# A change to a kernel

A Trainium2 kernel in raw Bass. Each change is traced through the code before it is run; then its result is given, and at the end why.

## The inputs

From the reference program:

~~~python
D_MODEL = 1024
BATCH = 1
SEQ = 128
DEPTH = 4
DEC_BATCH = 1
DEC_SEQ = 128
PAST_LEN = 128
GRID_W = 64
N_MIXERS = 3
N_POOL_LAYERS = (DEPTH + 2) // 3
N_ATTN_LAYERS = (DEPTH + 1) // 3
N_FOURIER_LAYERS = DEPTH // 3
POOL_WINDOWS = (2, 4, 8, 16)
POOL_GROUPS = 4
POOL_CH = D_MODEL // POOL_GROUPS
HEAD_DIM = 64
N_HEADS = D_MODEL // HEAD_DIM
WIN_ROWS = 8
WIN_COLS = 16
FOURIER_GROUPS = 4
N_EXPERTS = 16
N_EXPERT_GROUPS = 4
EXPERTS_PER_GROUP = N_EXPERTS // N_EXPERT_GROUPS
TOP_K = 2
D_EXPERT = 512
EPS = 1e-6
ATTN_SCALE = HEAD_DIM ** -0.5
kernel_name = 'hybrid_pool_natten_fourier_moe_dit_step'
_drawn_inputs = setup_inputs
def setup_inputs(seed: int = 0) -> dict:
    key = jax.random.key(seed)
    kk = jax.random.split(key, 24)
    D = D_MODEL
    def nrm(k, shape, s):
        return jax.random.normal(k, shape, jnp.float32) * s
    return {
        'x_prompt': nrm(kk[0], (BATCH, SEQ, D), 1.0),
        'x_sample': nrm(kk[1], (DEC_BATCH, DEC_SEQ, D), 1.0),
        'cache_k': nrm(kk[2], (DEC_BATCH, N_ATTN_LAYERS, PAST_LEN, N_HEADS, HEAD_DIM), 1.0),
        'cache_v': nrm(kk[3], (DEC_BATCH, N_ATTN_LAYERS, PAST_LEN, N_HEADS, HEAD_DIM), 1.0),
        'c': nrm(kk[4], (DEC_BATCH, D), 1.0),
        'c_ctx': nrm(kk[5], (D,), 1.0),
        'ada_w': nrm(kk[6], (DEPTH, D, 6 * D), 0.5 * D ** -0.5),
        'ada_b': nrm(kk[7], (DEPTH, 6 * D), 0.01),
        'norm1_g': 1.0 + nrm(kk[8], (DEPTH, D), 0.1),
        'norm2_g': 1.0 + nrm(kk[9], (DEPTH, D), 0.1),
        'pool_w': nrm(kk[10], (N_POOL_LAYERS, POOL_GROUPS, POOL_CH, POOL_CH), POOL_CH ** -0.5),
        'pool_scale': 1.0 + nrm(kk[11], (N_POOL_LAYERS, D), 0.1),
        'attn_wqkv': nrm(kk[12], (N_ATTN_LAYERS, D, 3 * D), D ** -0.5),
        'attn_wo': nrm(kk[13], (N_ATTN_LAYERS, D, D), D ** -0.5),
        'attn_rpb': nrm(kk[14], (N_ATTN_LAYERS, N_HEADS, 2 * WIN_ROWS - 1, 2 * WIN_COLS - 1), 0.1),
        'fourier_w': nrm(kk[15], (N_FOURIER_LAYERS, D, D), D ** -0.5),
        'router_w': nrm(kk[16], (D, N_EXPERTS), D ** -0.5),
        'router_b': nrm(kk[17], (N_EXPERTS,), 0.01),
        'moe_w_gate': nrm(kk[18], (DEPTH, N_EXPERTS, D, D_EXPERT), D ** -0.5),
        'moe_w_up': nrm(kk[19], (DEPTH, N_EXPERTS, D, D_EXPERT), D ** -0.5),
        'moe_w_down': nrm(kk[20], (DEPTH, N_EXPERTS, D_EXPERT, D), D_EXPERT ** -0.5),
        'final_norm_g': 1.0 + nrm(kk[21], (D,), 0.1),
    }
def setup_inputs(seed=0):
    import zlib
    import numpy as np
    out = dict(_drawn_inputs(seed))
    spreads = {}
    factors = {}
    for name, (base, spread) in spreads.items():
        noise = np.random.default_rng([zlib.crc32(name.encode()), seed]).standard_normal(out[name].shape)
        drawn = base * np.exp(spread * noise) if base else spread * noise
        out[name] = __import__('jax').numpy.asarray(drawn.astype(out[name].dtype))
    for name, factor in factors.items():
        out[name] = (out[name] * factor).astype(out[name].dtype)
    return out
~~~

## The kernel

This version passes the check below. Parts that the changes do not touch are left out, as marked.

~~~python
from contextlib import ExitStack
import numpy as np
import concourse.bass as bass
from concourse import mybir
F32 = mybir.dt.float32
F32R = mybir.dt.float32r
I32 = mybir.dt.int32
ALU = mybir.AluOpType
ACT = mybir.ActivationFunctionType
AX_X = mybir.AxisListType.X
P = 128
D = 1024
DB = D // P
SEQ = 128
NSEQ = 2
T = NSEQ * SEQ
DEPTH = 4
HEADS = 16
HD = 64
PAIRS = HEADS // 2
E = 16
GROUP = 4
NG = E // GROUP
F = 512
FB = F // P
SLOTS = 64
MAX_ROUNDS = T // SLOTS
EPS = 1e-6
SCALE = HD ** -0.5
GRID_W = 64
# ... lines 31 to 33 left out
HALF = D // 2
# ... lines 35 to 58 left out
LAYER_UNITS = NG * NU
PEELED = 3
EARLY = [{7: "rows"}] + [{1: "gates", 2: "turned", 7: "rows"}] * (DEPTH - 1)
LATE = [{44: "spare", 54: "channels", 64: "x"}] + [
    {34: "behind", 44: "spare", 54: "channels", 64: "x"}] * (DEPTH - 1)
SIDES = [{**EARLY[l], **LATE[l]} for l in range(DEPTH)]
SIDES_BEFORE = [sum(len(of) for of in SIDES[:l]) for l in range(DEPTH + 1)]
# ... lines 66 to 70 left out
for _l in range(DEPTH):
# ... lines 72 to 81 left out
for _l in range(DEPTH):
# ... lines 83 to 85 left out
B_GU, B_T, B_Y, B_G, B_ACC = 0, 1, 2, 3, 4
# ... lines 87 to 89 left out
ACTS = 3
GATES_W = 2 * GROUP
TURNED_W = SEQ + GATES_W
HT_BANKS = [[0, 1, 2, B_ACC + 2], [B_ACC, B_ACC + 1, B_ACC + 2, B_ACC + 3]]
# ... lines 94 to 100 stand in the diff
GROWN_BY = {3 * l + c: 2 * l + c for l in range(DEPTH) for c in (1, 2)}
C_IDENT, C_TRI, C_ONES, C_IOTA, C_SEL = 0, 128, 256, 384, 512
C_LIMITS, C_BEFORE, C_THRESH, C_PARTS, C_END = 1024, 1027, 1043, 1083, 1099
VALS = NSEQ * NG + NSEQ
def host_constants():
    i = np.arange(P)
    base = np.zeros((P, C_END), np.float32)
# ... lines 108 to 110 left out
    base[:, C_IOTA:C_IOTA + P] = (i % SLOTS)[None, :]
# ... lines 112 to 117 left out
    base[:, C_LIMITS:C_LIMITS + 3] = SLOTS * np.arange(1, 4)[None, :]
    j = np.arange(GROUP)
    base[:, C_BEFORE:C_BEFORE + 16] = (j[None, :] < j[:, None]).reshape(1, 16)
    base[:, C_THRESH:C_THRESH + 4 * VALS] = np.concatenate([np.tile(j - 1, NSEQ * NG), np.tile(j - 2, NSEQ)])[None, :]
# ... lines 122 to 141 left out
    both = np.concatenate([np.cos(wc), np.sin(wc)], axis=1) / 16.0
# ... lines 143 to 148 left out
def build(nc, x_prompt, x_sample, cache_k, cache_v, c, c_ctx, ada_w, ada_b, norm1_g, norm2_g, pool_w,
          pool_scale, attn_wqkv, attn_wo, attn_rpb, fourier_w, router_w, router_b, moe_w_gate, moe_w_up,
          moe_w_down, final_norm_g, k_base, k_pool, k_attn, k_four,
          y_prompt, y_sample, new_cache_k, new_cache_v):
    ctx = ExitStack()
    with ctx:
        def sb(name, shape, dt=F32, stack=ctx):
            return stack.enter_context(nc.sbuf_tensor(name, shape, dt))
        def sem(name):
            return ctx.enter_context(nc.semaphore(name))
        x = sb("x", [P, NSEQ, D])
        ring = sb("ring", [P, RING, UNIT])
        const = sb("const", [P, C_END])
        mods = sb("mods", [P, DEPTH, 6 * DB, NSEQ])
        amul = sb("amul", [P, DEPTH, 2, DB, NSEQ])
# ... lines 164 to 167 left out
        gb = sb("gb", [P, NSEQ, D])
        bias = gb.rearrange("p s (h k) -> p (s h) k", k=P)
        y = gb[:, 0, :].rearrange("p (s d) -> p s d", s=NSEQ)
        acts = gb[:, 1, 0:ACTS * FB * SLOTS].rearrange("p (a j c) -> p a j c", a=ACTS, j=FB)
        g2x = sb("g2x", [P, NSEQ, HALF])
# ... lines 173 to 176 left out
        ss = sb("ss", [P, NSEQ])
        ms = sb("ms", [P, NSEQ])
        rt = sb("rt", [P, NSEQ])
        rs = sb("rs", [P, NSEQ])
# ... lines 181 to 187 stand in the diff
        r_by = sb("r_by", [P, 2, VALS, GROUP])
        r_pair = r_by[:, :, :, :].rearrange("p i n e -> p (i n e)")[:, 0:NSEQ * NG * 6].rearrange("p (n i) -> p n i", i=6)
        mstat = r_ge[:, 0:2, 0:12].rearrange("p a (i n) -> p a i n", i=3)
        r_top = sb("r_top", [P, VALS, GROUP])
# ... lines 192 to 194 left out
        r_pm = sb("r_pm", [P, NSEQ, NG, GROUP])
        r_cnt = sb("r_cnt", [P, 8])
        gslot = sb("gslot", [P, GROUP])
        spare = sb("spare", [P, UNIT])
        gpair = sb("gpair", [P, GROUP, 2])
# ... lines 200 to 203 left out
        iota = const[:, C_IOTA:C_IOTA + SLOTS]
        limits = const[:, C_LIMITS:C_LIMITS + 3]
        before = const[:, C_BEFORE:C_BEFORE + 16]
        thresh = const[:, C_THRESH:C_THRESH + 4 * VALS].rearrange("p (n e) -> p n e", e=GROUP)
        parts = const[:, C_PARTS:C_PARTS + E]
        cond = vecs[:, 0:16]
        with ExitStack() as moe:
            hT = sb("hT", [P, DB, T], F32, moe)
            xh = sb("xh", [P, NSEQ, D], F32, moe)
            h_hi = sb("h_hi", [P, NSEQ, D], F32R, moe)
            h_lo = sb("h_lo", [P, NSEQ, D], F32R, moe)
            xg = sb("xg", [P, DB, GROUP, SLOTS], F32, moe)
            onehot = sb("onehot", [P, NSEQ, GROUP, P], F32R, moe)
            onehotT = sb("onehotT", [P, GROUP * NSEQ, TURNED_W], F32R, moe)
            gu = sb("gu", [P, FB, P], F32, moe)
            sg = sb("sg", [P, FB, SLOTS], F32, moe)
            sb("moe_end", [P, FB, SLOTS], F32, moe)
        with ExitStack() as moe2:
            sb("moe2_hT", [P, DB, T], F32, moe2)
            y_hi = sb("y_hi", [P, NSEQ, HALF], F32R, moe2)
            y_lo = sb("y_lo", [P, NSEQ, HALF], F32R, moe2)
        with ExitStack() as at:
# ... lines 226 to 230 left out
            vtok = sb("vtok", [P, NSEQ, D], F32, at)
# ... lines 232 to 251 left out
        with ExitStack() as last:
            sb("last_experts", [P, 13 * D + 64], F32, last)
            gain = sb("gain", [P, D], F32, last)
# ... lines 255 to 276 left out
        ps = ctx.enter_context(nc.psum_tensor("ps", [P, 8, 512], F32))
        bias_dram = nc.dram_tensor("bias_rows", [3, P, HEADS], F32, kind="Internal").ap()
# ... lines 279 to 302 left out
        s_sq = sem("s_sq")
        s_ms = sem("s_ms")
        s_rt = sem("s_rt")
        s_rs = sem("s_rs")
# ... lines 307 to 315 left out
        s_kc = sem("s_kc")
# ... lines 317 to 361 left out
        s_yf = sem("s_yf")
# ... lines 363 to 367 left out
        s_guc = sem("s_guc")
        s_turn = sem("s_turn")
        s_silu = sem("s_silu")
        s_prod = sem("s_prod")
# ... lines 372 to 377 stand in the diff
        Q0, K0, CK_TURNS, K_TURN0, V0, Q1A, Q1B, K1A, K1B, V1A, K_TURN1, V1B = 0, 2, 4, 6, 7, 9, 10, 11, 12, 13, 14, 15
        JOBS = "adad" + "aaa" + "ad" + "adad" + "aad"
        JOB_BANK = [0, 4, 5, 6, 7, 0, 4] + [5, 4] * 4 + [5]
        CLOSES = {Q0 + 1: 0, K0 + 1: 2, V0 + 1: 4, Q1B: 1, K1B: 3, V1B: 5}
# ... lines 382 to 384 left out
        SUM_BANKS = [0, 1, 2, B_ACC + 2]
        SPECTRUM_BANKS = [4, 5, 7, 6]
        COS, SIN = SEQ // 2 + 1, SEQ // 2 - 1
        SINES_AT = 2 * NSEQ * COS
# ... lines 389 to 392 left out
        def _(sp):
            def load(at, src):
                sp.dma_start(ring[:, at % RING, :], src).then_inc(s_slot[at % RING], 16)
            def load_wide(at, src):
                sp.dma_start(ring[:, at % RING, :].rearrange("p (b n) -> p b n", n=512), src).then_inc(s_slot[at % RING], 16)
            def room(at, l, base):
                if at >= RING:
                    sp.wait_ge(s_used, used(USE_OF[at - RING], l, base))
            def before_experts(l, base):
                for n, (kind, a, b) in enumerate(BEFORE_EXPERTS[l]):
# ... lines 403 to 407 left out
                    elif kind == "pool":
                        sp.dma_start(ring[:, at % RING, :].rearrange("p (g b d) -> p g b d", g=4, b=2),
# ... lines 410 to 416 left out
            def load_side(v, l):
                kind, e, h = GROUP_UNITS[v % NU]
                side = SIDES[l][v]
                sp.dma_start(sides[side], half(kind, l, v // NU * GROUP + e, h)).then_inc(s_side[side], 16)
            def load_late(l):
# ... lines 422 to 425 left out
                sp.wait_ge(s_lg, l + 1)
                load_side(7, l)
                sp.wait_ge(s_tok, 4 * (l + 1))
                load_side(at["channels"], l)
                sp.wait_ge(s_x_held, l + 1)
                load_side(at["x"], l)
            def first_round(l, base):
                n = 0
                for v in range(LAYER_UNITS):
                    if v in SIDES[l]:
                        continue
                    if n == AHEAD_OF_SIDES and l > 0:
                        sp.wait_ge(s_xr, 4 * (l + 1))
                        sp.wait_ge(s_kv, 32)
# ... lines 440 to 446 left out
                    load(at, half(kind, l, v // NU * GROUP + e, h))
                    n += 1
            def group(l, base, k):
                it = sp.snap(base + k)
                e0 = sp.snap((k & (NG - 1)) * GROUP)
                for v, (kind, e, h) in enumerate(GROUP_UNITS):
                    u = EXPERTS_AT[l] + v
                    sp.wait_ge(s_used, used(u - RING, l, it))
                    sp.sem_inc(s_issue, 1)
                    load(place(u + PEELED * NU, l), half(kind, l, e0 + e, h))
            base = 0
            for l in range(DEPTH):
                before_experts(l, base)
                first_round(l, base)
                sp.wait_ge(s_rounds, l + 1)
                n = sp.value_load(rounds[0:1, l:l + 1], min_val=1, max_val=MAX_ROUNDS)
                with sp.If(n > 1):
# ... lines 464 to 474 stand in the diff
            def ada_bias(t):
                if t >= 2:
                    pool.wait_ge(s_rows, t - 1)
# ... lines 478 to 495 left out
            pool.dma_start(kpool[:, :, :].rearrange("p g t -> p (g t)"), k_pool).then_inc(s_kc, 16)
# ... lines 497 to 507 left out
            for r in range(2):
                for kr in range(2):
                    src = bass.AP(tensor=bias_dram.tensor, offset=((kr - r + 1) * P + 1) * HEADS,
                                  ap=[[HEADS, GRID_W], [1, GRID_W * HEADS]])
                    pool.dma_start(braw[r * GRID_W:(r + 1) * GRID_W, kr, :, :].rearrange("p k h -> p (k h)"), src).then_inc(s_bias, 16)
# ... lines 513 to 521 left out
            pool.dma_start(kfour[:, :], k_four).then_inc(s_kc, 16)
# ... lines 523 to 526 left out
            pool.dma_start(kpool[:, :, :].rearrange("p g t -> p (g t)"), k_pool).then_inc(s_kc, 16)
            pool.wait_ge(s_behind, DEPTH - 1)
            pool.dma_start(gain[:, :], final_norm_g.partition_broadcast(P)).then_inc(s_kc, 16)
        @block.scalar
        def _(ac):
# ... lines 532 to 543 left out
            def square(src, s, i, at, wide):
                nc.scalar.activation(xh[:, s, at:at + wide], src, ACT.Square, accum_out=ssq[:, s, i:i + 1]).then_inc(s_sq, 1)
            def normed_rows(n, src):
                ac.wait_ge(s_ms, n + 1)
                nc.scalar.activation(rt[:, :], ms[:, :], ACT.Sqrt).then_inc(s_rt, 1)
                if n == 2 * DEPTH:
                    return
                ac.wait_ge(s_rs, n + 1)
                for r in range(2):
                    nc.scalar.activation(xh[:, 0, r * HALF:(r + 1) * HALF], src[r], ACT.Copy, scale=rs[:, 0:1]).then_inc(s_xha, 1)
            X_ROWS = [x[:, 0, r * HALF:(r + 1) * HALF] for r in range(2)]
            SUMS = [ps[:, B_ACC + r, :] for r in range(2)]
            def squares_of_sums(l, base):
                ac.wait_ge(s_cmb, base * 4)
                for r in range(2):
                    square(SUMS[r], 0, r, r * HALF, HALF)
                ac.wait_ge(s_xd, 2 * l - 1)
                square(x[:, 1, 0:HALF], 1, 0, 0, HALF)
            def new_rows():
                for r in range(2):
                    nc.scalar.activation(X_ROWS[r], SUMS[r], ACT.Copy).then_inc(s_xa, 1)
# ... lines 565 to 575 left out
            def first_gate_rows(l, s):
                for j in range(2):
                    ac.wait_ge(s_bc1, 4 * l + 2 * s + j + 1)
                    nc.scalar.activation(gb[:, s, j * HALF:(j + 1) * HALF], ps[:, GATE_BANKS[l][s][j], :],
                                         ACT.Copy).then_inc(s_gb, 1)
            def second_gate_row(l, s):
                ac.wait_ge(s_bc2, 2 * l + s + 1)
                for j in range(2):
                    part = slice(64 * j, 64 * (j + 1))
# ... lines 585 to 591 left out
            def mixer_pool(l):
                if l == 0:
                    for g in (0, 2):
                        ac.wait_ge(s_z, g + 1)
                        nc.scalar.activation(ztok[:, g, :, :].rearrange("p s n -> p (s n)"), ps[:, POOL_BANKS[g], :],
                                             ACT.Copy).then_inc(s_za, 1)
# ... lines 598 to 607 left out
            def attention(l, base):
                def empty(i, dst):
# ... lines 610 to 613 left out
                    nc.scalar.activation(dst, ps[:, JOB_BANK[i], :], ACT.Copy).then_inc(s_ja, 1)
# ... lines 615 to 626 left out
                def copy_turned(hp):
# ... lines 628 to 630 left out
                    nc.scalar.activation(pT[:, hp % 2, :, :], ps[:, 0:2, 0:3 * P], ACT.Copy).then_inc(s_pts, 1)
# ... lines 632 to 660 left out
            def token_sums(l):
                ac.wait_ge(s_mod, 3 * l + 1)
                for j in range(0, 4, 2):
                    ac.wait_ge(s_f1, j + 1)
                    for b in (2 * j, 2 * j + 1):
                        for s in range(NSEQ):
                            at = (b % 2) * T + s * SEQ
                            ins = nc.scalar.activation(fsum[:, b, s * SEQ:(s + 1) * SEQ], ps[:, SUM_BANKS[j], at:at + SEQ],
                                                       ACT.Copy, scale=amul[:, l, 0, b, s:s + 1])
                    ins.then_inc(s_f1a, 1)
            def fourier(l):
                for i in range(4):
                    ac.wait_ge(s_f2, i + 1)
                    bank = ps[:, SPECTRUM_BANKS[i], :]
                    nc.scalar.activation(fsine[:, i, :, 0:SIN], bank[:, SINES_AT:512].rearrange("p (c n) -> p c n", n=SIN),
                                         ACT.Copy).then_inc(s_f2a, 1)
                    first = bank[:, 0:SINES_AT].rearrange("p (c n) -> p c n", n=COS)
                    for c in range(2 * NSEQ):
                        g, s = 2 * (i // 2) + c // NSEQ, c % NSEQ
                        ends = fT[:, 2 * g + i % 2, s * SEQ:(s + 1) * SEQ].rearrange("p (e n) -> p e n", e=2)[:, :, 0]
                        ins = nc.scalar.activation(ends, first[:, c, 0:COS:COS - 1], ACT.Copy)
# ... lines 682 to 684 left out
            def router(l):
# ... lines 686 to 688 left out
                def high(i):
                    ac.wait_ge(s_tok, 4 * l + i + 1)
                    m = (i % 2) * 64
                    nc.scalar.activation(h_hi[:, i // 2, :].rearrange("p (b m) -> p b m", b=DB)[:, :, m:m + 64],
                                         ps[:, TOKEN_BANKS[i], :].rearrange("p (m b) -> p b m", b=DB), ACT.Copy).then_inc(s_thi, 1)
                high(0)
                ac.wait_ge(s_lg, l + 1)
                nc.scalar.activation(r_sc[:, :, :], ps[:, B_LOG, 0:2 * E].rearrange("p (s e) -> p s e", s=NSEQ),
                                     ACT.Sigmoid).then_inc(s_sig, 1)
# ... lines 698 to 704 stand in the diff
                for j in range(4):
                    ac.wait_ge(s_ga, it4 + (j + 1))
                    nc.scalar.activation(xg[:, 2 * j:2 * j + 2, :, :].rearrange("p b e s -> p (b e s)"),
                                         ps[:, (B_G, B_T)[j % 2], :], ACT.Copy).then_inc(s_xg, 1)
                def copy_gate_up(e):
                    ac.wait_ge(s_used, used(EXPERTS_AT[l] + AT_IN_GROUP[("up", e, 1)], l, it))
                    nc.scalar.activation(gu[:, :, :], ps[:, B_GU, :].rearrange("p (m j) -> p j m", j=FB),
                                         ACT.Copy).then_inc(s_guc, 1)
                def silu(e):
                    ac.wait_ge(s_turn, it4 + (e + 1))
                    nc.scalar.activation(sg[:, :, :], ps[:, B_T, :].rearrange("p (j c) -> p j c", c=P)[:, :, 0:SLOTS],
                                         ACT.Silu).then_inc(s_silu, 1)
                def high_y(e):
                    if e > 0 or not first:
                        ac.wait_ge(s_cmb, it4 + e)
                    for s in range(NSEQ):
                        ac.wait_ge(s_yf, it8 + (2 * e + s + 1))
                        nc.scalar.activation(y_hi[:, s, :], y[:, s, :], ACT.Copy).then_inc(s_yh, 1)
                copy_gate_up(0)
                for i in range(3):
                    n = min(3, GROUP * NSEQ - 3 * i)
                    ac.wait_ge(s_oht, it3 + (i + 1))
                    nc.scalar.activation(onehotT[:, 3 * i:3 * i + n, :].rearrange("p e t -> p (e t)"),
                                         ps[:, TURNED_BANKS[i], 0:n * TURNED_W], ACT.Copy).then_inc(s_ohs, 1)
                silu(0)
                copy_gate_up(1)
                high_y(0)
                silu(1)
                copy_gate_up(2)
# ... lines 734 to 741 stand in the diff
                    ac.wait_ge(s_x_in, 32)
                    for s in range(NSEQ):
                        square(x[:, s, :], s, 0, 0, D)
                    normed_rows(0, X_ROWS)
                else:
                    squares_of_sums(l, base)
                    normed_rows(2 * l, SUMS)
# ... lines 749 to 752 left out
                if l > 0:
                    new_rows()
# ... lines 755 to 760 left out
                normed_rows(2 * l + 1, X_ROWS)
                modulated(l, 1, 2 * l + 1)
                if KINDS[l] == 0:
                    for s in range(NSEQ):
                        second_gate_row(l, s)
                router(l)
# ... lines 767 to 778 stand in the diff
            def link(ins):
                links[0] += 1
                ins.then_inc(s_link, 1)
                v.wait_ge(s_link, links[0])
            v.wait_ge(s_vt, 1)
            v.tensor_copy(vecs[:, :], ps[:, 0, 0:80]).then_inc(s_vecs, 1)
            v.memset(posx[:, MAX_ROUNDS * NG, :, :], -1.0).then_inc(s_posx, 1)
            for s in range(NSEQ):
                v.tensor_copy(idg[:, s, 0:SEQ], ident).then_inc(s_idg, 1)
            v.memset(grow[:, :, :], 0.0).then_inc(s_y, 2 * GROUP)
            v.wait_ge(s_vecs, 1)
            def norm_chain(n):
                v.wait_ge(s_sq, SQUARES_BY[n])
# ... lines 792 to 795 left out
                v.tensor_scalar(ms[:, :], ss[:, :], 1.0 / D, EPS, ALU.mult, ALU.add).then_inc(s_ms, 1)
                v.wait_ge(s_rt, n + 1)
                link(v.reciprocal(rs[:, :], rt[:, :]))
                link(v.scalar_tensor_tensor(newton[:, :], rs[:, :], -0.5, rs[:, :], ALU.mult, ALU.mult))
                link(v.tensor_tensor(newton[:, :], newton[:, :], ms[:, :], ALU.mult))
                v.scalar_tensor_tensor(rs[:, :], newton[:, :], 1.5, rs[:, :], ALU.add, ALU.mult).then_inc(s_rs, 1)
                v.wait_ge(s_rs, n + 1)
            X_ROWS = [x[:, 1, r * HALF:(r + 1) * HALF] for r in range(2)]
            SUMS = [ps[:, B_ACC + 2 + r, :] for r in range(2)]
            def normed_rows():
                for r in range(2):
                    v.tensor_scalar(xh[:, 1, r * HALF:(r + 1) * HALF], X_ROWS[r], rs[:, 1:2], None, ALU.mult).then_inc(s_xhd, 1)
            def new_rows(l, base):
                v.wait_ge(s_cmb, base * 4)
                for r in range(2):
                    v.tensor_copy(X_ROWS[r], SUMS[r]).then_inc(s_xd, 1)
                v.wait_ge(s_xd, 2 * l)
                link(v.scalar_tensor_tensor(xh[:, 1, HALF:D], X_ROWS[1], 1.0, X_ROWS[1], ALU.mult, ALU.mult,
                                            accum_out=ssq[:, 1, 1:2]))
# ... lines 815 to 825 left out
            def ada_rows(t, l, base):
# ... lines 827 to 833 left out
                if cc == 1 and KINDS[of] == 0:
                    v.wait_ge(s_psr, 32 * (of // 3 + 1))
                    v.tensor_tensor(grow[half, of % 2, :], rows[half, :], psr[of][half, :], ALU.mult).then_inc(s_grow, 1)
# ... lines 837 to 843 left out
            def ada_mods(t):
# ... lines 845 to 850 left out
                else:
                    link(ins)
                    which = cc // 2
                    gain = vecs[:, 16 + which * 32 + of * DB:16 + which * 32 + (of + 1) * DB]
                    v.scalar_tensor_tensor(amul[:, of, which, :, :], mods[:, of, (1 + 3 * which) * DB:(2 + 3 * which) * DB, :], 1.0,
                                           gain.unsqueeze(2).to_broadcast([P, DB, NSEQ]), ALU.add, ALU.mult).then_inc(s_mod, 1)
# ... lines 857 to 859 left out
            def mixer_pool(l):
                if l > 0:
                    v.wait_ge(s_gb, 4 * (l + 1))
                    for g in range(4):
                        if g == 3:
                            v.wait_ge(s_used, used(UNIT_AT[("pool", 1, 0)], l, bases[l]))
                        else:
                            v.wait_ge(s_z, 3 + g + 1)
                        v.tensor_tensor(ztok[:, g, :, :], ps[:, POOL_BANKS[g], :].rearrange("p (s n) -> p s n", s=NSEQ),
                                        gb[:, :, g * 256:(g + 1) * 256], ALU.mult).then_inc(s_zd, 1)
# ... lines 870 to 872 left out
                v.wait_ge(s_used, used(UNIT_AT[("pool", 0, 0)], l, bases[l]))
                v.tensor_copy(ztok[:, 3, :, :].rearrange("p s n -> p (s n)"), ps[:, POOL_BANKS[3], :]).then_inc(s_zd, 1)
            def pool_added(l):
                j = l // 3
                v.wait_ge(s_gb, 4 * (l + 1))
                for g in range(4):
                    v.wait_ge(s_pm, 4 * j + g + 1)
                    cols = slice(g * 256, (g + 1) * 256)
# ... lines 881 to 883 left out
                    else:
                        v.tensor_tensor(x[:, :, cols], mixed, x[:, :, cols], ALU.add).then_inc(s_xr, 1)
            def projected(l, name, done_before, banks):
                for cc in range(2):
                    cols = slice(cc * HALF, (cc + 1) * HALF)
# ... lines 889 to 892 left out
                    v.wait_ge(s_used, used(UNIT_AT[(name, cc, 1)], l, bases[l]))
                    add_piece(ps[:, banks[2 * cc + 1], :], gb[:, 1, cols], x[:, 1, cols])
            def attention(l):
# ... lines 896 to 904 left out
                def bias_max(hp):
# ... lines 906 to 911 left out
                    v.tensor_scalar(mstat[:, par, 1, :], mstat[:, par, 0, :], -SCALE, None, ALU.mult).then_inc(s_max, 1)
# ... lines 913 to 927 left out
                for kr in range(2):
                    cols = slice(kr * GRID_W, (kr + 1) * GRID_W)
                    back = bass.AP(tensor=flat.tensor, offset=flat.offset + ((kr + 1) * GRID_W - 1) * HEADS,
                                   ap=[flat.ap[0], [1, HEADS], [-HEADS, GRID_W]])
                    v.scalar_tensor_tensor(bias[:, :, cols], back, 1.0 / SCALE, kattn[:, 0, cols].unsqueeze(1).to_broadcast([P, HEADS, GRID_W]),
                                           ALU.mult, ALU.add).then_inc(s_biased, 1)
# ... lines 934 to 971 left out
            def token_sums(l):
                v.wait_ge(s_mod, 3 * l + 1)
                for j in range(1, 4, 2):
# ... lines 975 to 983 left out
                    first = fsum[:, 2 * j - 2:2 * j + 2, :].rearrange("p b (s n) -> p b s n", s=NSEQ)[:, :, :, 0]
                    v.scalar_tensor_tensor(first, mods[:, l, 2 * j - 2:2 * j + 2, :], SEQ ** 0.5, first, ALU.mult, ALU.add).then_inc(s_f1s, 1)
# ... lines 986 to 1011 left out
            def router(l):
# ... lines 1013 to 1021 left out
                for i in range(3):
                    m = 3 - i
                    ins = v.tensor_tensor(r_pair[:, :, at:at + m], sel[:, :, i:i + 1].to_broadcast([P, NSEQ * NG, m]),
# ... lines 1025 to 1027 left out
                link(v.tensor_reduce(r_val[:, NSEQ * NG:VALS, :].rearrange("p s g -> p (s g)"), r_pair[:, :, :], AX_X, ALU.max))
# ... lines 1029 to 1032 left out
                link(v.tensor_tensor(r_ge[:, :, :], r_ge[:, :, :], before.unsqueeze(1).to_broadcast([P, VALS, 16]), ALU.mult))
# ... lines 1034 to 1038 left out
                best = r_top[:, NSEQ * NG:VALS, :].rearrange("p s g -> p (s g)")
                v.tensor_tensor(mask.rearrange("p s (g e) -> p (s g) e", e=GROUP), r_top[:, 0:NSEQ * NG, :],
                                best.unsqueeze(2).to_broadcast([P, NSEQ * NG, GROUP]), ALU.mult).then_inc(s_mask, 1)
# ... lines 1042 to 1046 left out
                link(v.scalar_tensor_tensor(pm.rearrange("p s g e -> p s (g e)"),
                                            ps[:, B_LOG, 2 * E:4 * E].rearrange("p (s e) -> p s e", s=NSEQ),
                                            1.0, mask, ALU.add, ALU.mult))
                def places(r):
                    return v.tensor_scalar(posx[:, r * NG:(r + 1) * NG, :, :], pm.rearrange("p s g e -> p g s e"),
                                           -1.0 - SLOTS * r, None, ALU.add)
                link(places(0))
            def after_first_places(l):
                mask, sc, pm = r_mask[:, :, :], r_sc[:, :, :], r_pm[:, :, :, :]
                link(v.tensor_tensor(r_w[:, :, :], sc, mask, ALU.mult))
                link(v.tensor_reduce(r_den[:, :], r_w[:, :, :], AX_X, ALU.add))
                link(v.reciprocal(r_den[:, :], r_den[:, :]))
                for s in range(NSEQ):
                    ins = v.tensor_scalar(gx[:, :, s, :], r_w[:, s, :].rearrange("p (g e) -> p g e", g=NG),
                                          r_den[:, s:s + 1], None, ALU.mult)
                link(ins)
            def rounds_of(l):
                pm = r_pm[:, :, :, :]
                for r in range(1, MAX_ROUNDS):
                    v.tensor_scalar(posx[:, r * NG:(r + 1) * NG, :, :], pm.rearrange("p s g e -> p g s e"),
                                    -1.0 - SLOTS * r, None, ALU.add)
# ... lines 1068 to 1073 stand in the diff
            for l in range(DEPTH):
                base = bases[l]
                if l == 0:
                    norm_chain(0)
                    normed_rows()
                    ada_rows(0, 0, 0)
                    ada_mods(0)
                else:
                    new_rows(l, base)
                    norm_chain(2 * l)
                    normed_rows()
# ... lines 1085 to 1109 left out
                normed_rows()
# ... lines 1111 to 1125 left out
                def onehots(group, count):
                    pos = posx[:, :, :, :].rearrange("p k s e -> p (k s e)")[:, bass.ds(group * 8, 8)]
                    v.tensor_tensor(onehot[:, :, :, 0:SLOTS].rearrange("p s e c -> p (s e) c"),
                                    iota.unsqueeze(1).to_broadcast([P, 8, SLOTS]),
                                    pos.unsqueeze(2).to_broadcast([P, 8, SLOTS]), ALU.is_equal).then_inc(s_oh, 1)
                    v.wait_ge(s_oh, count)
                def onehots_again(group):
                    pos = posx[:, :, :, :].rearrange("p k s e -> p (k s e)")[:, bass.ds(group * 8, 8)]
                    v.tensor_tensor(onehot[:, :, :, SLOTS:P].rearrange("p s e c -> p (s e) c"),
                                    iota.unsqueeze(1).to_broadcast([P, 8, SLOTS]),
                                    pos.unsqueeze(2).to_broadcast([P, 8, SLOTS]), ALU.is_equal).then_inc(s_oh2, 1)
                def gate_columns(group, count):
                    gate = gx[:, :, :, :].rearrange("p g s e -> p (g s e)")[:, bass.ds(group * 8, 8)].rearrange("p (s e) -> p s e", s=NSEQ)
                    cols = idg[:, :, SEQ:TURNED_W].rearrange("p s (e i) -> p s e i", i=2)
# ... lines 1140 to 1146 stand in the diff
                    def product(e):
                        v.wait_ge(s_silu, it4 + (e + 1))
                        v.tensor_tensor(acts[:, e % ACTS, :, :], sg[:, :, :],
                                        ps[:, B_T, :].rearrange("p (j c) -> p j c", c=P)[:, :, SLOTS:2 * SLOTS],
                                        ALU.mult).then_inc(s_prod, 1)
                    def output(e):
                        v.wait_ge(s_used, used(EXPERTS_AT[l] + AT_IN_GROUP[("dn", e, 1)], l, it))
                        v.wait_ge(s_y, it8 + (2 * GROUP + 2 * e))
                        for s in range(NSEQ):
                            v.scalar_tensor_tensor(y[:, s, :], ps[:, DOWN_BANKS[e % 2], :], gslot[:, e:e + 1], g2x[:, s, :],
                                                   ALU.mult, ALU.mult).then_inc(s_yf, 1)
                    def low_y(e):
                        if e > 0 or not first:
                            v.wait_ge(s_cmb, it4 + e)
                        for s in range(NSEQ):
                            v.wait_ge(s_yh, it8 + (2 * e + s + 1))
                            v.tensor_tensor(y_lo[:, s, :], y[:, s, :], y_hi[:, s, :].bitcast(F32), ALU.subtract).then_inc(s_y, 1)
                    v.wait_ge(s_ohs, it3 + 3)
                    flat = onehotT[:, :, :].rearrange("p e t -> p (e t)").bitcast(F32)
                    per = NSEQ * TURNED_W + 2
                    of = [bass.AP(tensor=flat.tensor, offset=flat.offset + s * TURNED_W + SEQ, ap=[flat.ap[0], [per, GROUP], [1, 2]])
                          for s in range(NSEQ)]
                    v.tensor_tensor(gpair[:, :, :], of[0], of[1], ALU.add).then_inc(s_gslot, 1)
                    v.wait_ge(s_gslot, it * 2 + 1)
                    v.tensor_tensor(gslot[:, :], gpair[:, :, 0], gpair[:, :, 1], ALU.add).then_inc(s_gslot, 1)
                    onehots(k_next, it + (l + 2))
                    onehots_again(k_next)
                    gate_columns(v.snap(k_next & (NG - 1)), it + (l + 2))
                    v.wait_ge(s_gslot, it * 2 + 2)
                    product(0)
                    output(0)
                    low_y(0)
                    product(1)
                    product(2)
                    output(1)
                    product(3)
# ... lines 1183 to 1189 stand in the diff
                after_first_places(l)
                gate_columns(0, base + (l + 1))
                rounds_of(l)
                if l == 0:
                    ada_begun(3, 0, 0)
# ... lines 1195 to 1212 stand in the diff
                return passed(place(u, l), l, base)
            def passed(at, l, base):
                pe.wait_ge(s_slot[at % RING], landed(at, l, base))
                return ring[:, at % RING, :]
            def ada(t, a, b, l, base):
                if a == 0 and t > 0:
                    pe.wait_ge(s_mod, t)
                for i in range(a, b):
                    w = unit(UNIT_AT[("ada", t, i)], l, base)
                    for j in range(4):
# ... lines 1223 to 1228 stand in the diff
            def keep_busy(n):
                for i in range(n):
                    pe.transpose(ps[:, 2, (i % 4) * P:(i % 4 + 1) * P], ident, ident)
            def ada_turn(t):
# ... lines 1233 to 1305 left out
            def pool_tokens(l):
                j = l // 3
                pe.wait_ge(s_kc, 16 if j == 0 else 48)
# ... lines 1309 to 1335 left out
            def attention(l, base):
# ... lines 1337 to 1376 left out
                def scores(hp):
                    if hp >= 1:
                        pe.wait_ge(s_exp, 4 * hp)
                    for i, (q, keys) in enumerate(((qT[:, hp, 0:SEQ], kT[:, hp, 0:SEQ]), (qT[:, hp, SEQ:T], kT[:, hp, SEQ:T]),
                                                   (qT[:, hp, SEQ:T], ckT[:, hp, :]))):
                        for e in range(2):
                            part = slice(e * HD, (e + 1) * HD)
# ... lines 1384 to 1393 left out
                def attend(hp):
# ... lines 1395 to 1397 left out
                    for i, (at, values) in enumerate(((0, vtok[:, 0, :]), (SEQ, vtok[:, 1, :]), (SEQ, cv[:, :]))):
                        for e in range(2):
                            cols = slice((2 * hp + e) * HD, (2 * hp + e + 1) * HD)
# ... lines 1401 to 1477 left out
            def fourier(l, base):
                n = 2 * l
                pe.wait_ge(s_kc, 32)
# ... lines 1481 to 1566 left out
            for l in range(DEPTH):
# ... lines 1568 to 1610 left out
                def group(it, k):
                    first = k == 0
# ... lines 1613 to 1616 left out
                    def half(kind, e, h):
                        v = (PEELED if k is None else k) * NU + AT_IN_GROUP[(kind, e, h)]
                        u = EXPERTS_AT[l] + v
                        if k is None:
                            at = place(u, l)
                            pe.wait_ge(s_slot[at % RING], landed(at, l, it) - 32 * PEELED)
# ... lines 1623 to 1678 left out
                    def down(e):
# ... lines 1680 to 1684 left out
                        else:
                            pe.wait_ge(s_yf, it8 + 2 * (e - 1))
# ... lines 1687 to 1695 left out
                    def combine(e, it8, ago=0):
                        for s in range(NSEQ):
                            pe.wait_ge(s_y, it8 + (2 * GROUP * (1 - ago) + 2 * e + s + 1))
                            for of in (y_hi, y_lo):
                                for r in range(2):
                                    part = slice(r * SLOTS, (r + 1) * SLOTS)
                                    mm = pe.matmul(ps[:, B_ACC + 2 * s + r, :], onehotT[part, NSEQ * e + s, 0:SEQ],
                                                   of[part, s, :], start=False, stop=False, skip_group_check=True)
                        mm.then_inc(s_cmb, 1)
# ... lines 1705 to 1707 left out
                    if first:
                        gate_up(0, 0)
                    else:
                        combine(GROUP - 1, it8, 1)
                    gather(2)
                    gather(3)
                    if not first:
# ... lines 1715 to 1724 left out
                    combine(0, it8)
# ... lines 1726 to 1731 left out
                    combine(1, it8)
                    down(3)
                    combine(2, it8)
                    return combine
                combine = group(pe.snap(base + 0), 0)
                for k in range(1, PEELED):
                    combine = group(pe.snap(base + k), k)
                pe.wait_ge(s_rounds, l + 1)
# ... lines 1740 to 1750 stand in the diff
_INS = ["x_prompt", "x_sample", "cache_k", "cache_v", "c", "c_ctx", "ada_w", "ada_b", "norm1_g", "norm2_g", "pool_w",
        "pool_scale", "attn_wqkv", "attn_wo", "attn_rpb", "fourier_w", "router_w", "router_b", "moe_w_gate", "moe_w_up",
        "moe_w_down", "final_norm_g"]
_OUTS = [((1, 128, 1024), "float32"), ((1, 128, 1024), "float32"),
# ... lines 1755 to 1773 left out
~~~

## The check

Each version is built for the chip and then run in the instruction-level simulator with its race detector on. The run must end, and the outputs must be finite and agree with the reference within bounds. A version can fail by a data race, a semaphore race, a deadlock, NaN or inf, wrong values, a read of memory that it has not written, or a refusal by the build. The simulator fills memory that was never written with NaN and refuses most reads of bytes that still belong to an earlier tile.

## Change 1, to the kernel above

~~~diff
--- before.py
+++ after.py
@@ -94,7 +94,7 @@
 POOL_BANKS = [B_ACC + 3, B_ACC + 2, B_ACC, B_ACC + 1]
 B_PART, B_LOG, TOKEN_BANKS = 0, B_Y, [B_ACC, B_ACC + 1, B_ACC + 2, B_T]
 GATE_BANKS = [[(0, 1, 2, 2), (0, 1, 1, 1)], [(0, 1, 6, 7), (0, 1, 2, 7)], [(0, 1, 2, 3), (0, 1, 2, 7)], [(0, 1, 2, 2), (0, 1, 1, 1)]]
-SQUARES = [2, 8, 3, 4, 3, 4, 3, 8, 3]
+SQUARES = [2, 8, 3, 4, 3, 4, 3, 8, 4]
 SQUARES_BY = [sum(SQUARES[:n + 1]) for n in range(2 * DEPTH + 1)]
 PIECES = [1, 4, 2, 2, 2, 2, 2, 4, 2]
 TURNED_BEFORE = [n - (n > 4) for n in range(2 * DEPTH)]
@@ -181,7 +181,7 @@
         newton = sb("newton", [P, NSEQ])
         posx = sb("posx", [P, MAX_ROUNDS * NG + 1, NSEQ, GROUP])
         gx = sb("gx", [P, NG, NSEQ, GROUP])
-        rounds = sb("rounds", [P, DEPTH], I32)
+        rounds = sb("rounds", [P, DEPTH + 1], I32)
         r_sc = sb("r_sc", [P, NSEQ, E])
         r_val = sb("r_val", [P, VALS, GROUP])
         r_ge = sb("r_ge", [P, VALS, 16])
@@ -372,6 +372,10 @@
         s_y = sem("s_y")
         s_cmb = sem("s_cmb")
         s_yo = sem("s_yo")
+        s_last = sem("s_last")
+        s_more = sem("s_more")
+        s_gained = sem("s_gained")
+        s_scaled = sem("s_scaled")
         s_out = sem("s_out")
         s_kv = sem("s_kv")
         N_VECTOR_LOADS = 5
@@ -464,11 +468,10 @@
                     with sp.Fori(NG, n * NG) as k:
                         group(l, base, k)
                 base = sp.snap(base + n * NG)
-            for s in range(NSEQ):
-                for r in range(2):
-                    sp.wait_ge(s_yo, 2 * s + r + 1)
-                    cols = slice(r * HALF, (r + 1) * HALF)
-                    sp.dma_start((y_prompt, y_sample)[s][0][:, cols], x[:, s, cols]).then_inc(s_out, 16)
+            for r in range(2):
+                sp.wait_ge(s_yo, r + 1)
+                cols = slice(r * HALF, (r + 1) * HALF)
+                sp.dma_start(y_sample[0][:, cols], x[:, 1, cols]).then_inc(s_out, 16)
             sp.wait_ge(s_out, 64)
         @block.gpsimd
         def _(pool):
@@ -698,7 +701,7 @@
                 for i in range(1, 4):
                     high(i)
                 nc.scalar.preload_act_table(ACT.Silu)
-            def group(l, it, first):
+            def group(l, it, first, last=False):
                 it4 = ac.snap(it * 4)
                 it8 = ac.snap(it * 8)
                 it3 = ac.snap(it * 3)
@@ -734,8 +737,23 @@
                 silu(2)
                 copy_gate_up(3)
                 silu(3)
-                for e in range(1, GROUP):
+                for e in range(1, GROUP - last):
                     high_y(e)
+            def last_rows():
+                ac.wait_ge(s_last, 1)
+                for r in range(2):
+                    square(SUMS[r], 0, r, r * HALF, HALF)
+                ac.wait_ge(s_last, 2)
+                for r in range(2):
+                    square(ps[:, B_ACC + 2 + r, :], 1, r, r * HALF, HALF)
+                normed_rows(2 * DEPTH, None)
+                ac.wait_ge(s_rs, 2 * DEPTH + 1)
+                for r in range(2):
+                    ac.wait_ge(s_gained, r + 1)
+                    nc.scalar.activation(X_ROWS[r], X_ROWS[r], ACT.Copy, scale=rs[:, 0:1]).then_inc(s_scaled, 1)
+                for r in range(2):
+                    ac.wait_ge(s_scaled, r + 1)
+                    ac.dma_start(y_prompt[0][:, r * HALF:(r + 1) * HALF], X_ROWS[r]).then_inc(s_out, 16)
             base = 0
             for l in range(DEPTH):
                 if l == 0:
@@ -767,12 +785,16 @@
                 group(l, ac.snap(base + 0), True)
                 ac.wait_ge(s_rounds, l + 1)
                 n = ac.value_load(rounds[0:1, l:l + 1], min_val=1, max_val=MAX_ROUNDS)
-                with ac.Fori(1, n * NG) as k:
+                if l == DEPTH - 1:
+                    ac.wait_ge(s_more, 1)
+                    more = ac.value_load(rounds[0:1, DEPTH:DEPTH + 1], min_val=0, max_val=MAX_ROUNDS - 1)
+                with ac.Fori(1, n * NG if l < DEPTH - 1 else more * NG + (NG - 1)) as k:
                     group(l, ac.snap(base + k), False)
+                if l == DEPTH - 1:
+                    group(l, ac.snap(base + (more * NG + (NG - 1))), False, True)
                 base = ac.snap(base + n * NG)
                 nc.scalar.preload_act_table(ACT.Sqrt)
-            squares_of_sums(DEPTH, base)
-            normed_rows(2 * DEPTH, None)
+            last_rows()
         @block.vector
         def _(v):
             links = [0]
@@ -1068,6 +1090,8 @@
                 link(v.tensor_reduce(r_cnt[:, 0:1], ps[:, B_LOG, 4 * E:5 * E], AX_X, ALU.max))
                 link(v.tensor_tensor(r_cnt[:, 1:4], r_cnt[:, 0:1].to_broadcast([P, 3]), limits, ALU.is_gt))
                 link(v.tensor_reduce(r_cnt[:, 4:5], r_cnt[:, 1:4], AX_X, ALU.add))
+                if l == DEPTH - 1:
+                    v.tensor_copy(rounds[:, DEPTH:DEPTH + 1], r_cnt[:, 4:5]).then_inc(s_more, 1)
                 v.tensor_scalar(rounds[:, l:l + 1], r_cnt[:, 4:5], 1.0, None, ALU.add).then_inc(s_rounds, 1)
                 v.wait_ge(s_rounds, l + 1)
             bases = [0]
@@ -1140,7 +1164,7 @@
                     v.tensor_copy(cols[:, :, :, 0], gate).then_inc(s_idg, 1)
                     v.wait_ge(s_idg, count * 2 + (NSEQ - 1))
                     v.tensor_tensor(cols[:, :, :, 1], gate, cols[:, :, :, 0].bitcast(F32), ALU.subtract).then_inc(s_idg, 1)
-                def group(it, k_next, first):
+                def group(it, k_next, first, last=False):
                     it4 = v.snap(it * 4)
                     it8 = v.snap(it * 8)
                     it3 = v.snap(it * 3)
@@ -1183,7 +1207,8 @@
                     low_y(1)
                     for e in (2, 3):
                         output(e)
-                        low_y(e)
+                        if not (last and e == 3):
+                            low_y(e)
                 v.wait_ge(s_posx, 1)
                 onehots(0, base + (l + 1))
                 onehots_again(0)
@@ -1195,18 +1220,28 @@
                 v.wait_ge(s_g2x, 2 * (l + 1))
                 group(v.snap(base + 0), 1, True)
                 n = v.value_load(rounds[0:1, l:l + 1], min_val=1, max_val=MAX_ROUNDS)
-                with v.Fori(1, n * NG) as k:
+                if l == DEPTH - 1:
+                    v.wait_ge(s_more, 1)
+                    more = v.value_load(rounds[0:1, DEPTH:DEPTH + 1], min_val=0, max_val=MAX_ROUNDS - 1)
+                with v.Fori(1, n * NG if l < DEPTH - 1 else more * NG + (NG - 1)) as k:
                     group(v.snap(base + k), v.snap(k + 1), False)
+                if l == DEPTH - 1:
+                    group(v.snap(base + (more * NG + (NG - 1))), v.snap(n * NG), False, True)
                 bases.append(v.snap(base + n * NG))
-            new_rows(DEPTH, bases[DEPTH])
+            def gained(s, r):
+                cols = slice(r * HALF, (r + 1) * HALF)
+                v.tensor_tensor(x[:, s, cols], ps[:, B_ACC + 2 * s + r, :], gain[:, cols], ALU.mult).then_inc(s_gained, 1)
+            v.wait_ge(s_kc, 64)
+            v.wait_ge(s_last, 1)
+            gained(0, 0)
+            gained(0, 1)
+            v.wait_ge(s_last, 2)
+            gained(1, 0)
             norm_chain(2 * DEPTH)
-            v.wait_ge(s_kc, 64)
-            for s in range(NSEQ):
-                for r in range(2):
-                    cols = slice(r * HALF, (r + 1) * HALF)
-                    src = ps[:, B_ACC + r, :] if s == 0 else x[:, s, cols]
-                    v.scalar_tensor_tensor(x[:, s, cols], src, rs[:, s:s + 1], gain[:, cols],
-                                           ALU.mult, ALU.mult).then_inc(s_yo, 1)
+            v.wait_ge(s_gained, 3)
+            v.tensor_scalar(x[:, 1, 0:HALF], x[:, 1, 0:HALF], rs[:, 1:2], None, ALU.mult).then_inc(s_yo, 1)
+            v.scalar_tensor_tensor(x[:, 1, HALF:D], ps[:, B_ACC + 3, :], rs[:, 1:2], gain[:, HALF:D],
+                                   ALU.mult, ALU.mult).then_inc(s_yo, 1)
         @block.tensor
         def _(pe):
             def unit(u, l, base):
@@ -1223,6 +1258,14 @@
                         mm = pe.matmul(ps[32 * j:32 * (j + 1), B_ADA, :], cact[:, i, :], w[:, j * 512:(j + 1) * 512],
                                        start=(i == 0 or (t, i) == (3, 4)), stop=(i == ADA_UNITS - 1 or (t, i) == (3, 3)))
                     mm.then_inc(s_used, 1)
+            def last_combine(before8):
+                for s in range(NSEQ):
+                    pe.wait_ge(s_yf, before8 + (2 * GROUP - 1 + s))
+                    for r in range(2):
+                        part = slice(r * SLOTS, (r + 1) * SLOTS)
+                        mm = pe.matmul(ps[:, B_ACC + 2 * s + r, :], onehotT[part, NSEQ * (GROUP - 1) + s, 0:SEQ].bitcast(F32),
+                                       y[part, s, :], start=False, stop=False, skip_group_check=True)
+                    mm.then_inc(s_last, 1)
             def fill(l, part, base):
                 t, ends = FILLS[l]
                 ada(t, ends[part], ends[part + 1], l, base)
@@ -1740,11 +1783,17 @@
                 n = pe.value_load(rounds[0:1, l:l + 1], min_val=1, max_val=MAX_ROUNDS)
                 with pe.Fori(PEELED, n * NG) as k:
                     combine = group(pe.snap(base + k), None)
+                if l == DEPTH - 1:
+                    pe.wait_ge(s_more, 1)
+                    more = pe.value_load(rounds[0:1, DEPTH:DEPTH + 1], min_val=0, max_val=MAX_ROUNDS - 1)
+                    before_last = pe.snap(base + (more * NG + (NG - 1)))
                 base = pe.snap(base + n * NG)
                 if l + 1 < DEPTH:
                     fill(l + 1, 0, base)
-                combine(GROUP - 1, pe.snap(base * 8), 1)
-                if l + 1 < DEPTH:
+                if l == DEPTH - 1:
+                    last_combine(pe.snap(before_last * 8))
+                else:
+                    combine(GROUP - 1, pe.snap(base * 8), 1)
                     fill(l + 1, 1, base)
                     if l == 2:
                         keep_busy(14)
~~~

### Trace

1. The diff, in order.
- `SQUARES[8]` goes from 3 to 4, which touches `SQUARES_BY[8]` and the `s_sq` wait.
- `rounds` gains a column: [P, 5] I32, 4 bytes per partition more.
- New semaphores: `s_last`, `s_more`, `s_gained`, `s_scaled`.
- SP stores only `x[:, 1]`, on `s_yo` 1 and 2. The `s_out` 64 wait stays.
- Scalar: `group` takes `last`, which drops `high_y(3)`. `last_rows` reads PSUM banks 4 to 7, writes `xh`, `ssq` and `x[:, 0]`, and stores `y_prompt`.
- Scalar loop: in layer 3 the last group is split off, using `more`.
- Vector: writes `rounds[:, 4]`; `last` drops `low_y(3)`; same split; a new tail with `gained`.
- Tensor: `last_combine` uses `y` in fp32, banks 4 to 7, and `s_last`. It replaces the last `combine` of layer 3.

2. Trip counts. `more` is `r_cnt[:, 4:5]` and `n` is that plus 1. With `more` = 0, `Fori(1, more * NG + (NG - 1))` runs k = 1, 2 and the split group is k = 3, so with group 0 there are four. With `more` = 1 it runs k = 1 to 6, then 7. With `more` = 3 it runs k = 1 to 14, then 15. Tensor runs 0, 1, 2 and then `Fori(PEELED, n * NG)`, which gives the same totals. The vector split passes `k_next` = n * NG, at most 16, and `posx` has 17 rows. That index is in bounds.

3. Who writes `rounds[0:1, 4]` before the loads? `v.tensor_copy(rounds[:, DEPTH:DEPTH + 1], r_cnt[:, 4:5]).then_inc(s_more, 1)` follows the linked reduce. Scalar, vector and tensor each wait `s_more` 1 before their `value_load`. SP does not read that column. Closed by those waits.

4. `last_combine` counts. `before_last` = base + 4 * more + 3, taken before `base` is replaced. `s_yf` grows by 8 a group; expert 3, row s, brings it to it8 + 2 * 3 + s + 1 = it8 + 7 + s. The wait is `before8 + (2 * GROUP - 1 + s)` = it8 + 7 + s. They agree.

5. Operands of `last_combine`. `onehotT[part, 6 + s, 0:128].bitcast(F32)` is [64, 128], and `y[part, s, :]` is [64, 512] fp32; the output is one bank of 512 fp32. Both operands start at partition 0 or 64 together. The two row halves go to different banks, as in `combine`. The one-hot values are exact, so `y` replaces `y_hi` plus `y_lo` without loss. `start=False` keeps the accumulation, and `combine(2)` has already written these columns. Legal, and the value is right.

6. Does dropping `high_y(3)` and `low_y(3)` starve a wait? `output(3)` waits `s_y` at it8 + 14, reached after `low_y(2)`: 8 from the memset, 8 per earlier group, 6 here. Scalar's last `s_cmb` wait is it4 + 2. `combine(2)` needs `s_y` at it8 + 8 + 6, which `low_y(2)` gives. The full `s_cmb` total was waited on by `squares_of_sums(DEPTH, base)` and `new_rows(DEPTH, ...)`, both removed. No printed wait is starved.

7. `xh` shares bytes with `y_hi` and `y_lo`. `hT` takes 2048 words; `xh` then covers words 2048 to 4095, `y_hi` 2048 to 3071, and `y_lo` 3072 to 4095. Can `square(SUMS[0], 0, ...)` overwrite `y_hi` while `combine(2)` reads it? It waits `s_last` 1, raised by a later matmul, and the Trainium skill's TensorE page states that matmuls complete in program order. Vector's read of `y_hi` in `low_y(2)` precedes its `s_y` increment, which Tensor waited on. `last_combine` reads `y`, in `gb`, not these bytes. Closed.

8. `x` in the tail. It carries a side unit in layer 3 (v = 64), used in peeled group 2 because 64 is below 72. Tensor finishes that before raising `s_last`, so `gained` writes after it. Scalar scales `X_ROWS[r]` after `s_gained` r + 1 and stores after `s_scaled` r + 1. Vector waits `s_gained` 3 before re-reading `x[:, 1, 0:HALF]`. `gain` starts at word 13 * 1024 + 64 = 13376, where the `moe` stack ends, and `v.wait_ge(s_kc, 64)` precedes its first read. Closed.

9. Norm and stores. Scalar raises `s_sq` four times, matching `SQUARES[8]`; `ssq[:, 0:2, 0:2]` is written and `PIECES[8]` is 2. The adding lines of `norm_chain` are left out. `normed_rows(2 * DEPTH, None)` returns after the square root, and `s_rs` 9 orders `rs`. `s_out` gets 32 from SP and 32 from the Activation queue, and only the full 64 is waited on. `s_yo` reaches 2, which is all SP needs.

10. PSUM banks in the tail. `last_combine` raises `s_last` to 1 after banks 4 and 5. While it writes banks 6 and 7, the other engines touch only 4 and 5, so there is no write conflict. What orders the two readers? Scalar runs `ac.wait_ge(s_last, 1)` and then `square(SUMS[r], 0, r, r * HALF, HALF)`, reading bank 4, then bank 5. Vector runs `v.wait_ge(s_last, 1)` and then `gained(0, 0)` with `ps[:, B_ACC + 2 * s + r, :]`, also bank 4, then bank 5. Both cover all 128 partitions and 512 columns.

11. Could another wait separate them? Vector's `s_sq` wait sits in `norm_chain`, after all three `gained` calls. Scalar's `s_gained` waits come after its four squares. Neither stands between the reads. One increment releases both engines onto bank 4. At `s_last` 2 the same happens on bank 6: `square(ps[:, B_ACC + 2 + r, :], 1, ...)` against `gained(1, 0)`. Bank 7 is clean, because vector reads it after `norm_chain`.

12. Do two reads count? The Trainium skill's PSUM page says two engines on one bank and quadrant at once raise a collision error, reads against reads included, with wrong data for the readers. The earlier code kept them apart: scalar squared banks 4 and 5 while vector copied 6 and 7, and scalar then took `x[:, 1, 0:HALF]` from SBUF after `s_xd`. A byte-level detector could ignore two reads of the same bytes, which leaves real room for a pass.

13. Weighing. Counts, aliases, trip counts and operand types all close. What remains is the unordered pair of scalar and vector reads on bank 4, then bank 6, present on every schedule because one increment frees both. The forecast is a PSUM bank conflict first met at bank 4. If read pairs are not flagged, the version should pass, its riskiest access then being the `xh` squares over `y_hi`, closed by `ac.wait_ge(s_last, 1)`.

Verdict before the run: it fails with a data race (chance of passing: 46 in 100).

### Result

The version failed with a data race.

~~~text
PsumBankConflict: PSUM bank conflict (core 0): Activation READ(ps) and the earlier DVE READ(ps) both use PSUM bank 4, partitions 0-31, and nothing orders them: the earlier instruction is DVE instruction #865 and engine Activation is only synchronized with DVE instructions through #863.
Prior Instruction I-6039 : DVE TensorTensor wait:S[s_last]>=1 out=[dt.float32@x_set:[[2048, 128], [1, 512]]] in=[dt.float32@ps_set+2048:[[4096, 128], [1, 512]], dt.float32@gain_set:[[1024, 128], [1, 512]]] op=AluOpType.mult  update:S[s_gained]++1
Current Instruction I-3990 : ACT Activation wait:S[s_last]>=1 out=[dt.float32@xh_set:[[2048, 128], [1, 512]], dt.float32@ssq_set:[[8, 128], [1, 1]]] in=[dt.float32@ps_set+2048:[[4096, 128], [1, 512]], 0, 1, 0] func=ActivationFunctionType.Square  update:S[s_sq]++1
~~~

## Trying a fix

Steps 10 and 11 found this fault: DVE #865 is gained(0, 0), and the Activation read is the first square; both wait only for s_last 1 and read bank 4. The repair must order each square before the matching gained, on banks 5 and 6 too; s_sq already counts the squares.

~~~diff
--- before.py
+++ after.py
@@ -1230,4 +1230,5 @@
                 bases.append(v.snap(base + n * NG))
             def gained(s, r):
+                v.wait_ge(s_sq, SQUARES_BY[2 * DEPTH - 1] + 2 * s + r + 1)
                 cols = slice(r * HALF, (r + 1) * HALF)
                 v.tensor_tensor(x[:, s, cols], ps[:, B_ACC + 2 * s + r, :], gain[:, cols], ALU.mult).then_inc(s_gained, 1)
~~~

SQUARES_BY[7] is 35, so the three gained calls wait for s_sq 36, 37 and 38: the squares of banks 4, 5 and 6. Bank 7 already follows the wait for 39. Scalar raises these counts without waiting for s_gained, so no cycle forms. The risks are an s_sq increment in left-out lines and a fault hidden later in the tail; the printed counts and aliases make a pass likely. Chance of passing: 87 in 100.

The patched version passed the check.

The run confirms that the check accepts the waits for banks 4, 5 and 6; the patched version was not run on a chip. The patch cures the fault: each of the three multiplies now starts only after the square of its own bank, and may still overlap the square of a later bank. The order need not be the one that the try says it must be: scalar could instead wait for `s_gained` 1, 2 and 3 before the squares of banks 4, 5 and 6, which was not run. In the cause, "both wait only for s_last 1" passes over `v.wait_ge(s_kc, 64)`, which does not part the reads.

## Why change 1 failed

The rule that decides is the one step 12 takes from the PSUM page: two engines need an order on a shared bank and quadrant, even to read.

In the kernel before the change, vector's `new_rows` copied banks 6 and 7 while scalar squared 4 and 5, and vector's own read of 4 and 5 followed `norm_chain`.

A chip would be harmed whenever the reads overlap. On a chip, not run.

The trace in hindsight. The forecast was right, and steps 10 and 11 decided it.

Step 13's "bank 4, then bank 6" leaves out bank 5, which step 10 had listed and which the repair also guards. The message names bank 4 alone.

The result settles step 12's doubt whether "A byte-level detector could ignore two reads": READ against READ is refused.

Step 8's "64 is below 72" and the place of the side unit in `x` rest on left-out lines; step 9 says itself that part of `norm_chain` is left out. The patched version's passing run supports the closings of steps 2 to 9 in the simulator, step 2 only for the values of `more` that its inputs give.

To carry over. When a change moves or adds an access to PSUM, list each engine's banks in order and look for waits that order any two accesses by different engines to the same bank and quadrant, reads against reads included.
